# A change to a kernel

A Trainium2 kernel in Tile. Each change is traced through the code before it is run; then its result is given, and at the end why.

## The inputs

From the reference program:

~~~python
D_MODEL = 2048
BATCH = 1
SEQ = 512
DEPTH = 1
N_MIXERS = 3
PLE_DIM = 256
D_FF = 4 * D_MODEL
CHUNK = 64
EPS = 1e-6
GLA_HEADS = 4
GLA_DK = D_MODEL // 2 // GLA_HEADS
GLA_DV = D_MODEL // GLA_HEADS
GLA_GATE_RANK = 16
GLA_GATE_NORM = 16.0
HGRN_EXPAND = 128
HGRN_HEADS = D_MODEL // HGRN_EXPAND
HGRN_DK = HGRN_EXPAND
HGRN_DV = D_MODEL // HGRN_HEADS
SSM_EXPAND = 2
SSM_DINNER = SSM_EXPAND * D_MODEL
SSM_HEADDIM = 64
SSM_HEADS = SSM_DINNER // SSM_HEADDIM
SSM_GROUPS = 8
SSM_STATE = 128
SSM_CONV = 4
SSM_CONV_DIM = SSM_DINNER + 2 * SSM_GROUPS * SSM_STATE
N_GLA = len(range(0, DEPTH, N_MIXERS))
N_HGRN = len(range(1, DEPTH, N_MIXERS))
N_SSM = len(range(2, DEPTH, N_MIXERS))
kernel_name = 'hybrid_gla_hgrn2_mamba2_trunk'
~~~

The reference program's inputs, by name, type and shape:

~~~text
x: float32 [1, 512, 2048]
p: float32 [1, 1, 512, 256]
norm_mix: float32 [1, 2048]
norm_mlp: float32 [1, 2048]
norm_ple: float32 [1, 2048]
norm_final: float32 [2048]
w_up: float32 [1, 2048, 8192]
w_down: float32 [1, 8192, 2048]
w_ple_proj: float32 [1, 256, 2048]
w_ple_gate: float32 [1, 2048, 2048]
gla_w_in: float32 [1, 2048, 6160]
gla_w_gk2: float32 [1, 16, 1024]
gla_b_gk: float32 [1, 1024]
gla_gn: float32 [1, 512]
gla_w_out: float32 [1, 2048, 2048]
hgrn_lb_logits: float32 [1, 2048]
hgrn_w_in: float32 [0, 2048, 8192]
hgrn_gn: float32 [0, 128]
hgrn_w_out: float32 [0, 2048, 2048]
ssm_w_in: float32 [0, 2048, 10304]
ssm_conv_w: float32 [0, 4, 6144]
ssm_conv_b: float32 [0, 6144]
ssm_dt_bias: float32 [0, 64]
ssm_a_log: float32 [0, 64]
ssm_d: float32 [0, 64]
ssm_norm: float32 [0, 4096]
ssm_w_out: float32 [0, 4096, 2048]
~~~

## The kernel

This version passes the check below. Parts that the changes do not touch are left out, as marked.

~~~python
from contextlib import ExitStack
import numpy as np
import concourse.bass as bass
import concourse.tile as tile
from concourse import mybir
from concourse._compat import with_exitstack
F32 = mybir.dt.float32
F32R = mybir.dt.float32r
U8 = mybir.dt.uint8
I32 = mybir.dt.int32
AF = mybir.ActivationFunctionType
ALU = mybir.AluOpType
P = 128
T = 512
D = 2048
DFF = 8192
NK = D // P
NTT = T // P
H = 4
DK = 256
DV = 512
RANK = 16
PLE = 256
EPS = 1e-6
QUARTERS = (16, 4, 1)
REGIONS = ((0, 96), (96, 160), (160, 192))
NKP = NK // 2
HT = T // 2
NG = DFF // 256
SLICES = (4, 3, 3, 3, 3)
PLAIN = (0, 3, 7)
_INS = [
# ... lines 33 to 35 left out
def shape_constants():
# ... lines 37 to 47 left out
    masks.append(np.tile(np.eye(P, dtype=np.float32), (1, NTT)))
    return ident, restart, np.ascontiguousarray(np.concatenate(masks, axis=1))
@with_exitstack
def trunk_kernel(ctx, tc, a, out):
    nc = tc.nc
    const = ctx.enter_context(tc.tile_pool(name="const", bufs=1))
    wpool = ctx.enter_context(tc.tile_pool(name="wpool", bufs=1))
    spool = ctx.enter_context(tc.tile_pool(name="spool", bufs=34))
    small = ctx.enter_context(tc.tile_pool(name="small", bufs=8))
    scope = ExitStack()
    acon = scope.enter_context(tc.tile_pool(name="acon", bufs=1))
    apool = scope.enter_context(tc.tile_pool(name="apool", bufs=2))
    mm = ctx.enter_context(tc.tile_pool(name="mm", bufs=6, space=bass.MemoryType.PSUM))
    at = ctx.enter_context(tc.tile_pool(name="at", bufs=2, space=bass.MemoryType.PSUM))
    dram = ctx.enter_context(tc.tile_pool(name="dram", bufs=1, space=bass.MemoryType.DRAM))
    def slot(shape, name, dtype=F32):
        return spool.tile(shape, dtype, tag="s", name=name)
    def tiny(shape, name):
        return small.tile(shape, F32, tag="tiny", name=name)
    def bank(name):
        return mm.tile([P, 512], F32, tag="mm", name=name)
    def abank(name):
        return at.tile([P, 512], F32, tag="at", name=name)
    ident = const.tile([P, P], F32, name="ident")
    nc.sync.dma_start(ident, a["c_ident"])
    ones = const.tile([P, P], F32, name="ones")
    nc.vector.memset(ones, 1.0)
    VOFF = {}
    vcols = const.tile([P, 64], F32, name="vcols")
    off = 0
    for n in ("norm_mix", "norm_mlp", "norm_ple", "gla_b_gk", "gla_gn"):
        VOFF[n] = off
        off += a[n].shape[1] // P
    vrows = [const.tile([n, P], F32, name=f"vrows{b}") for b, n in enumerate((16, off - 16))]
    for n in VOFF:
        k = a[n].shape[1] // P
        eng, dst = (nc.scalar, vrows[0]) if n == "norm_mix" else (nc.gpsimd, vrows[1][VOFF[n] - 16:VOFF[n] - 16 + k, :])
        eng.dma_start(dst, a[n].rearrange("o (k p) -> (o k) p", p=P))
    def vec_columns(b):
        n, o = ((16, 0), (off - 16, 16))[b]
        ps = bank(f"ps_vec{b}")
        nc.tensor.transpose(out=ps[:, :n], in_=vrows[b], identity=ident[:n, :n])
        nc.vector.tensor_copy(vcols[:, o:o + n], ps[:, :n])
    def vec(n, k):
        return vcols[:, VOFF[n] + k:VOFF[n] + k + 1]
    restart = acon.tile([P, T], F32, name="restart")
    masks = acon.tile([P, 384 * len(QUARTERS) + T], U8, name="masks")
    att_diag = acon.tile([P, T], F32, name="att_diag")
    warm = bank("ps_warm")
    for _ in range(9):
        nc.tensor.matmul(warm[:, :P], lhsT=ones, rhs=ones, start=True, stop=True)
    xT_d = dram.tile([NK, P, T], F32, name="xT_d")
    gated_d = dram.tile([NK, P, T], F32, name="gated_d")
    h_d = dram.tile([NKP, P, 2, T], F32, name="h_d")
    z_d = dram.tile([NG, P, 2, T], F32, name="z_d")
    pp_d = dram.tile([NTT, P, D], F32, name="pp_d")
    wpool.tile([P, 2048], F32, tag="raw", name="raw_size", bufs=3)
    def wtile(shape, tag, name, dtype=F32):
        return wpool.tile(shape, dtype, tag=tag, name=name, bufs={"raw": 3, "whi": 4, "wlo": 4, "ld": 2}[tag])
    def load_w(src, shape, name):
        raw = wtile(shape, "raw", f"raw_{name}")
        nc.sync.dma_start(raw, src)
        hi = wtile(shape, "whi", f"whi_{name}", F32R)
        nc.scalar.copy(hi, raw)
        lo = wtile(shape, "wlo", f"wlo_{name}", F32R)
        nc.vector.tensor_tensor(out=lo, in0=raw, in1=hi.bitcast(F32), op=ALU.subtract)
        return hi, lo
    def w_rows(w, k0, nk, c0, nc_):
        return w[k0 * P:(k0 + nk) * P, c0:c0 + nc_].rearrange("(k p) c -> p k c", p=P)
    def mm3(ps, wa, wb, first, last):
        nc.tensor.matmul(ps, lhsT=wa[0], rhs=wb[0], start=first, stop=False)
        nc.tensor.matmul(ps, lhsT=wa[0], rhs=wb[1], start=False, stop=False)
        nc.tensor.matmul(ps, lhsT=wa[1], rhs=wb[0], start=False, stop=last)
    def hl(t):
        return t[:, 0, :], t[:, 1, :]
    def step(bg):
        if bg is not None:
            next(bg, None)
    def proj_a(w, k0, xs, c0, ncols, evac, bg=None, name="pa"):
        n = len(xs)
        for g in range(ncols // 256):
            pss = [bank(f"ps_{name}{g}_{i}") for i in range(2)]
            for k4 in range(n // 4):
                hi, lo = load_w(w_rows(w, k0 + 4 * k4, 4, c0 + 256 * g, 256), [P, 4, 256], f"{name}{g}_{k4}")
                for kk in range(4):
                    k = 4 * k4 + kk
                    for i in range(2):
                        s = slice(i * P, (i + 1) * P)
                        mm3(pss[i], (hi[:, kk, s], lo[:, kk, s]), hl(xs[k]), k == 0, k == n - 1)
                step(bg)
            for i in range(2):
                evac(2 * g + i, pss[i])
    def proj_b(w, xs, c0, evac, bg=None, name="pb"):
        n = len(xs)
        pss = [bank(f"ps_{name}_{t}") for t in range(NTT)]
# ... lines 143 to 153 left out
    def rstd_of(ssum, n, w, name):
        ms = tiny([P, w], f"ms_{name}")
        nc.vector.tensor_scalar(out=ms, in0=ssum, scalar1=1.0 / n, scalar2=EPS, op0=ALU.mult, op1=ALU.add)
        hb = small.tile([P, w], I32, tag="tiny", name=f"hb_{name}")
# ... lines 158 to 169 left out
    def token_sums(sq, name):
        ps = abank(f"ps_ts_{name}")
        for t in range(NTT):
            nc.tensor.matmul(ps[:, t:t + 1], lhsT=sq[:, t * P:(t + 1) * P], rhs=ones[:, :1], start=True, stop=True)
        return ps[:, :NTT]
    def bcast(r, dst, name):
        dg = slot([P, NTT, P], f"dg_{name}")
        nc.vector.tensor_tensor(
            out=dg, in0=ident.unsqueeze(1).broadcast_to([P, NTT, P]),
            in1=r.unsqueeze(2).broadcast_to([P, NTT, P]), op=ALU.mult)
        ps = abank(f"ps_bc_{name}")
        nc.tensor.matmul(ps, lhsT=ones, rhs=dg.rearrange("p a b -> p (a b)"), start=True, stop=True)
        nc.scalar.copy(dst, ps)
    x2 = a["x"].rearrange("o t d -> (o t) d")
    w_in = a["gla_w_in"].rearrange("o k c -> (o k) c")
    rb = const.tile([P, T], F32, name="rb")
    rtok = const.tile([P, NTT], F32, name="rtok")
    rinv = const.tile([P, NTT], F32, name="rinv")
    ssq = const.tile([P, 8, NTT], F32, name="ssq")
    X = [None] * NK
    def load(shape, name):
        return wtile(shape, "ld", name)
    xc = [None] * (NK // 2)
    def x_load(cc):
        xc[cc] = slot([P, NTT, 256], f"x_{cc}")
        nc.sync.dma_start(xc[cc], x2[:, cc * 256:(cc + 1) * 256].rearrange("(j p) c -> p j c", p=P))
    def x_tile(k):
        ps = abank(f"ps_xT{k}")
        for j in range(NTT):
            nc.tensor.transpose(
                out=ps[:, j * P:(j + 1) * P], in_=xc[k // 2][:, j, (k % 2) * P:(k % 2 + 1) * P], identity=ident)
        if k == 0:
            vec_columns(0)
        xt = slot([P, 2, T], f"X_{k}", F32R)
        nc.scalar.activation(out=xt[:, 0, :], in_=ps, func=AF.Copy, scale=vec("norm_mix", k))
        nc.vector.scalar_tensor_tensor(
            out=xt[:, 1, :], in0=ps, scalar=vec("norm_mix", k), in1=xt[:, 0, :].bitcast(F32),
            op0=ALU.mult, op1=ALU.subtract)
        X[k] = xt
        raw = slot([P, T], f"xr_{k}")
        nc.vector.tensor_copy(raw, ps)
        nc.gpsimd.dma_start(xT_d[k], raw)
    def x_squares(cc):
        junk = slot([P, NTT, 256], f"xsq_{cc}")
        for j in range(NTT):
            nc.scalar.activation(
                out=junk[:, j, :], in_=xc[cc][:, j, :], func=AF.Square, accum_out=ssq[:, cc, j:j + 1])
# ... lines 217 to 221 left out
    def evac_q(h):
        q[h] = slot([P, 2, T], f"q_{h}")
        def f(i, ps):
            nc.vector.scalar_tensor_tensor(
                out=q[h][:, i, :], in0=ps, scalar=DK ** -0.5, in1=rb, op0=ALU.mult, op1=ALU.mult)
        return f
    def evac_k(h):
        k_[h] = slot([P, 2, T], f"k_{h}")
        def f(i, ps):
            nc.vector.tensor_tensor(out=k_[h][:, i, :], in0=ps, in1=rb, op=ALU.mult)
        return f
    ps_lr = bank("ps_lr")
    pss = [bank(f"ps_qk0_{i}") for i in range(4)]
    wqk = [None] * (NK // 4)
    def qk_weights(k4):
        wqk[k4] = [
            load_w(w_rows(w_in, 4 * k4, 4, 1024 * b, 256), [P, 4, 256], f"qk0_{b}_{k4}") for b in range(2)]
    def low_rank(k):
        wt = ws[k // 8][:, k % 8, :]
        if k:
            nc.tensor.matmul(ps_lr[:96, :], lhsT=wt[:, :96], rhs=X[k][:, 1, :], start=False, stop=False)
        nc.tensor.matmul(ps_lr, lhsT=wt, rhs=X[k][:, 0, :], start=k == 0, stop=k == NK - 1)
        if not k:
            nc.tensor.matmul(ps_lr[:96, :], lhsT=wt[:, :96], rhs=X[k][:, 1, :], start=False, stop=False)
    x_load(0)
    x_tile(0)
    qk_weights(0)
    x_tile(1)
    x_load(1)
    x_squares(0)
    ready = 2
    for k in range(NK):
        if k % 4 == 1 and k < NK - 3:
            qk_weights(k // 4 + 1)
        for i in range(4):
            hi, lo = wqk[k // 4][i // 2]
            s = slice((i % 2) * P, (i % 2 + 1) * P)
            mm3(pss[i], (hi[:, k % 4, s], lo[:, k % 4, s]), hl(X[k]), k == 0, k == NK - 1)
        if k == 0:
            vec_columns(1)
            lr_raw = slot([P, NK, RANK], "lr_raw")
            nc.scalar.dma_start(lr_raw, w_in[:, 6144:6160].rearrange("(k p) c -> p k c", p=P))
            ws = []
            for b in range(2):
                t = slot([P, NK // 2, P], f"lr_w{b}", F32R)
                nc.vector.memset(t.bitcast(F32), 0.0)
                nc.vector.tensor_copy(t, t.bitcast(F32))
                src = lr_raw[:, b * 8:(b + 1) * 8, :]
                for o in (0, 32, 64):
                    nc.scalar.copy(t[:, :, o:o + RANK], src)
                nc.vector.tensor_tensor(out=t[:, :, 96:96 + RANK], in0=src, in1=t[:, :, 0:RANK].bitcast(F32), op=ALU.subtract)
                ws.append(t)
        if k > 1:
            low_rank(k - 2)
        for _ in range(2):
            if ready < NK:
                if ready % 2 == 0 and ready // 2 + 1 < NK // 2:
                    x_load(ready // 2 + 1)
                x_tile(ready)
                if ready % 2:
                    x_squares(ready // 2)
                ready += 1
        if k == 2:
            w2_raw = slot([P, 1024], "w2_raw")
            nc.gpsimd.memset(w2_raw, 0.0)
            for b in (0, 32, 64, 96):
                nc.gpsimd.dma_start(w2_raw[b:b + RANK, :], a["gla_w_gk2"].rearrange("o r c -> (o r) c"))
            W2 = slot([P, 1024], "W2", F32R)
            nc.scalar.copy(W2, w2_raw)
            nc.vector.tensor_tensor(out=W2[64:96, :], in0=w2_raw[64:96, :], in1=W2[64:96, :].bitcast(F32), op=ALU.subtract)
            nc.gpsimd.dma_start(restart, a["c_restart"])
            nc.gpsimd.memset(att_diag, 0.0)
            nm = a["c_masks"].shape[1]
            for o in range(0, nm, 1024):
                w = min(1024, nm - o)
                mf = slot([P, w], f"mask_f{o}")
                nc.gpsimd.dma_start(mf, a["c_masks"][:, o:o + w])
                nc.gpsimd.tensor_copy(masks[:, o:o + w], mf)
        if k == NK - 4:
            ssum = tiny([P, NTT], "ssum_x")
            nc.vector.tensor_reduce(out=ssum, in_=ssq.rearrange("p c j -> p j c"), axis=mybir.AxisListType.X, op=ALU.add)
            r = rstd_of(ssum, D, NTT, "x")
            nc.vector.tensor_copy(rtok, r)
# ... lines 305 to 312 left out
    L = slot([P, T], "L", F32R)
# ... lines 314 to 340 left out
    AH = [None] * 3
    def scores(h):
# ... lines 343 to 356 left out
        ps = abank(f"ps_l64_{h}")
# ... lines 358 to 362 left out
        def put64():
            nc.vector.tensor_copy(
                att_diag.rearrange("p (j t) -> p j t", t=P)[:64, :, 64:],
                ps[:64, :256].rearrange("p (j t) -> p j t", t=64))
        def make(n):
# ... lines 368 to 379 left out
            qt = apool.tile([P, 2, NTT, 192], F32, tag="qt", name=f"qt_{h}_{n}")
            def region(i):
                a, b = REGIONS[i]
                return qt.rearrange("p d j x -> p (d j) x")[:, :, a:b].rearrange(
                    "p g (b f t) -> p g b f t", f=3 - i, t=n)
            def later(x, i):
                return x.rearrange("p d (g b f t) -> p (d g) b f t", g=NTT, f=4, t=n)[:, :, :, i + 1:, :]
# ... lines 387 to 394 left out
        def use(n, kt, qt):
            pss = [abank(f"ps_l{n}_{h}_{b}") for b in range(2)]
            for j in range(NTT):
                for d in range(2):
                    nc.tensor.matmul(
                        pss[j // 2][:, (j % 2) * 192:(j % 2 + 1) * 192], lhsT=kt[:, d, j * P:(j + 1) * P],
                        rhs=qt[:, d, j, :], start=d == 0, stop=d == 1)
            return pss
        def put(n, pss):
            m0 = 384 * QUARTERS.index(n)
            for b in range(2):
                for i, (x, y) in enumerate(REGIONS):
                    def cut(t):
                        return t.rearrange("p (g x) -> p g x", g=2)[:, :, x:y].rearrange(
                            "p g (b f t) -> p g b f t", f=3 - i, t=n)
                    nc.vector.copy_predicated(
                        out=att_diag[:, b * 256:(b + 1) * 256].rearrange(
                            "p (g b f t) -> p g b f t", g=2, f=4, t=n)[:, :, :, i + 1:, :],
                        mask=cut(masks[:, m0:m0 + 384]), data=cut(pss[b][:, :384]))
# ... lines 414 to 446 left out
        def off(dst, sj, t0, nt):
            for d in range(2):
                nc.tensor.matmul(
                    dst, lhsT=ek[:, d, sj * P:(sj + 1) * P], rhs=eq[:, d, t0 * P:(t0 + nt) * P],
                    start=d == 0, stop=d == 1)
# ... lines 452 to 473 left out
    G = [None] * H
    def evac_v(h):
        v[h] = [None] * NTT
        def f(t, ps):
            r = rtok[:, t:t + 1]
            if t == NTT - 1:
                vt = slot([P, DV], f"v_{h}_{t}")
                nc.scalar.activation(out=vt, in_=ps, func=AF.Copy, scale=r)
            else:
                vt = slot([P, 2, DV], f"v_{h}_{t}", F32R)
                nc.scalar.activation(out=vt[:, 0, :], in_=ps, func=AF.Copy, scale=r)
                nc.vector.scalar_tensor_tensor(
                    out=vt[:, 1, :], in0=ps, scalar=r, in1=vt[:, 0, :].bitcast(F32), op0=ALU.mult, op1=ALU.subtract)
            v[h][t] = vt
# ... lines 488 to 490 left out
        def f(i, ps):
            g = G[h][i // 2]
            nc.vector.tensor_tensor(out=g[:, i % 2, :], in0=ps, in1=rb, op=ALU.mult)
            if i % 2:
                sg = slot([P, 2, T], f"sg_{h}_{i // 2}")
                nc.scalar.activation(out=sg, in_=g, func=AF.Sigmoid)
                for b in range(2):
                    nc.vector.scalar_tensor_tensor(
                        out=g[:, b, :], in0=sg[:, b, :], scalar=vec("gla_gn", i - 1 + b), in1=g[:, b, :],
                        op0=ALU.mult, op1=ALU.mult)
        return f
    GH = [None] * NK
    def load_gated(i):
        raw = slot([P, T], f"gr_{i}")
        nc.gpsimd.dma_start(raw, gated_d[i])
        split_gated(i, raw)
    def split_gated(i, src):
        t = slot([P, 2, T], f"GH_{i}", F32R)
        nc.scalar.copy(t[:, 0, :], src)
        nc.vector.tensor_tensor(out=t[:, 1, :], in0=src, in1=t[:, 0, :].bitcast(F32), op=ALU.subtract)
        GH[i] = t
# ... lines 512 to 541 left out
    def chain(*gens):
        for g in gens:
            if g is not None:
                yield from g
    def drain(g):
        for _ in g:
            pass
    for h in range(H):
        if h:
# ... lines 551 to 554 left out
            bg = scores(h)
        else:
            bg = chain(decay(h), scores(h))
        proj_b(w_in, X, 2048 + 512 * h, evac_v(h), bg, f"v{h}")
# ... lines 559 to 561 left out
    for i in range(12):
        load_gated(i)
        step(bg)
    drain(bg)
    scope.close()
    mpool = ctx.enter_context(tc.tile_pool(name="mpool", bufs=1))
    def spare_tile(shape, name):
        return mpool.tile(shape, F32, tag="d", name=name)
    def temp(name):
        return spare_tile([P, T], name)
    def wide(name):
        return mpool.tile([P, 8, HT], F32, tag="w", name=name)
    acc2 = mpool.tile([P, T], F32, tag="acc2", name="acc2")
    def add_squares(src, name, first):
        if first:
            nc.scalar.activation(out=acc2, in_=src, func=AF.Square)
        else:
            sq = temp(f"sq_{name}")
            nc.scalar.activation(out=sq, in_=src, func=AF.Square)
            nc.vector.tensor_tensor(out=acc2, in0=acc2, in1=sq, op=ALU.add)
    S3, S1, R2, R4, A11, A12, A22 = range(7)
    spare = {}
    def operand_slots(kp, name):
        sums_ = [slot([P, 4, HT], f"{name}S{p}_{kp}", F32R) for p in range(2)]
        if kp % 2 == 0:
            b_ = [slot([P, 4, HT], f"{name}A{p}_{kp}", F32R) for p in range(2)]
            spare[name] = b_
            runs = [[(0, 3, b_[p][:, 0:3, :])] for p in range(2)]
        else:
            e = slot([P, 4, HT], f"{name}A_{kp}", F32R)
            b_ = spare[name]
            runs = [[(0, 2, e[:, 2 * p:2 * p + 2, :]), (2, 1, b_[p][:, 3:4, :])] for p in range(2)]
# ... lines 594 to 598 left out
    def operands(kp, u, d, name):
        sums_, runs, ops = operand_slots(kp, name)
        ub = u.rearrange("p k (h t) -> p (k h) t", h=2)
        nc.vector.tensor_tensor(out=d[:, 0:2, :], in0=ub[:, 0:2, :], in1=ub[:, 1:4:2, :], op=ALU.subtract)
        nc.vector.tensor_tensor(out=d[:, 2, :], in0=ub[:, 0, :], in1=d[:, 1, :], op=ALU.subtract)
        nc.vector.tensor_tensor(out=d[:, 3, :], in0=ub[:, 2, :], in1=d[:, 2, :], op=ALU.subtract)
        nc.scalar.copy(sums_[0], d)
        nc.vector.tensor_tensor(out=sums_[1], in0=d, in1=sums_[0].bitcast(F32), op=ALU.subtract)
        for (o, n, hi), (_, _, lo) in zip(*runs):
            for first, m, blk in ((0, 1, 0), (1, 1, 2), (2, 1, 3)) if n < 3 else ((0, 1, 0), (1, 2, 2)):
                if not o <= first < o + n:
                    continue
                src = ub[:, blk:blk + m, :]
                f = first - o
                nc.scalar.copy(hi[:, f:f + m, :], src)
                nc.vector.tensor_tensor(
                    out=lo[:, f:f + m, :], in0=src, in1=hi[:, f:f + m, :].bitcast(F32), op=ALU.subtract)
        return ops
    late = {}
    XOPS = [None] * NKP
    def evac_out(i, ps):
        kp = i // 2
        if i % 2 == 0:
            late["x"] = load([P, 2, T], f"xres_{kp}")
            nc.gpsimd.dma_start(late["x"], xT_d[i:i + 2].rearrange("k p t -> p k t"))
            if kp == 5:
                late["s"] = wtile([P, 2, 2, T], "raw", "u_late")
            if kp in (5, 6):
                late["u"] = late["s"][:, kp - 5, :, :]
            else:
                late["w"] = wide(f"u_{kp}")
                late["u"] = late["w"][:, 0:4, :].rearrange("p (a h) t -> p a (h t)", a=2)
            late[kp] = late["u"]
        h = late["x"][:, i % 2, :]
        nc.vector.tensor_tensor(out=h, in0=ps, in1=h, op=ALU.add)
        nc.vector.scalar_tensor_tensor(
            out=late["u"][:, i % 2, :], in0=h, scalar=vec("norm_mlp", i), in1=rb, op0=ALU.mult, op1=ALU.mult)
        add_squares(h, f"mlp_{i}", i == 0)
        if i % 2:
            nc.gpsimd.dma_start(h_d[kp], late["x"])
            if kp < 5:
                XOPS[kp] = operands(kp, late["u"], late["w"][:, 4:8, :], "X")
    w_out = a["gla_w_out"].rearrange("o k c -> (o k) c")
    proj_a(w_out, 0, GH, 0, D, evac_out, None, "wo")
    for kp in (5, 6, 7):
        XOPS[kp] = operands(kp, late[kp], late["w"][:, 4:8, :], "X")
    f2 = mpool.tile([P, T], F32, tag="f2", name="f2")
    g2 = mpool.tile([P, T], F32, tag="g2", name="g2")
    def rest_of_scale():
        ssum = token_sums(acc2, "mlp")
        ms = tiny([P, NTT], "ms2")
        nc.vector.tensor_scalar(out=ms, in0=ssum, scalar1=1.0 / D, scalar2=EPS, op0=ALU.mult, op1=ALU.add)
        r = rstd_of(ssum, D, NTT, "mlp")
        f = tiny([P, NTT], "f")
        nc.vector.tensor_tensor(out=f, in0=r, in1=rinv, op=ALU.mult)
        ft = tiny([P, NTT], "ft")
        nc.vector.tensor_tensor(out=ft, in0=f, in1=f, op=ALU.mult)
        bcast(ft, f2, "f2")
        gi_ = tiny([P, NTT], "gi")
        nc.vector.tensor_tensor(out=gi_, in0=ms, in1=r, op=ALU.mult)
        nc.vector.tensor_tensor(out=gi_, in0=gi_, in1=rtok, op=ALU.mult)
        gt = tiny([P, NTT], "gt")
        nc.vector.tensor_tensor(out=gt, in0=gi_, in1=gi_, op=ALU.mult)
        bcast(gt, g2, "g2")
    w_up = a["w_up"].rearrange("o k c -> (o k) c")
    w_dn = a["w_down"].rearrange("o k c -> (o k) c")
    B11, T1, T3, B22, B21, T2, T4 = range(1, 8)
    PRODUCTS = ((A11, B11), (R2, T2), (S3, T3), (S1, T1), (A12, B21), (R4, B22), (A22, T4))
    BANK = ((0, 0), (0, 1), (1, 0), (1, 1), (2, 0), (2, 1), (3, 0))
    def group_banks(g, name):
        out_ = []
        for b in range(4):
            pool, tag = (at, "at") if g % 2 and b > 1 else (mm, "mm")
            out_.append(pool.tile([P, 2, HT], F32, tag=tag, name=f"ps_{name}_{b}"))
        return out_
    def chunk_sums(w, k4, g, name):
        raw = wtile([P, 2, 8, P], "raw", f"raw_{name}")
        rows = raw.rearrange("p q (k b n) c -> p (q k) b (n c)", k=2, b=2)
        nc.sync.dma_start(rows[:, :, 0, :], w_rows(w, 4 * k4, 4, 256 * g, 256))
        tc.keep_in_program_order(nc.vector.tensor_tensor(
            out=raw[:, :, 2:4, :], in0=raw[:, :, 1:5:3, :], in1=raw[:, :, 0:1, :].broadcast_to([P, 2, 2, P]),
            op=ALU.add))
        nc.vector.tensor_tensor(out=raw[:, :, 6, :], in0=raw[:, :, 2, :], in1=raw[:, :, 4, :], op=ALU.add)
        nc.vector.tensor_tensor(out=raw[:, :, 7, :], in0=raw[:, :, 6, :], in1=raw[:, :, 5, :], op=ALU.add)
        return raw
    def chunk(ps, raw, k4, xops, first, last, name):
        for q_ in range(2):
            hi = wtile([P, 8, P], "whi", f"whi_{name}_{q_}", F32R)
            nc.scalar.copy(hi[:, 1:8, :], raw[:, q_, 1:8, :])
            lo = wtile([P, 8, P], "wlo", f"wlo_{name}_{q_}", F32R)
            nc.vector.tensor_tensor(
                out=lo[:, 1:8, :], in0=raw[:, q_, 1:8, :], in1=hi[:, 1:8, :].bitcast(F32), op=ALU.subtract)
            for n, (xa, wb) in enumerate(PRODUCTS):
                b, half = BANK[n]
                xh, xl = xops[2 * k4 + q_][xa]
                dst = ps[b][:, half, :]
                nc.tensor.matmul(
                    dst, lhsT=hi[:, wb, :], rhs=xh, start=first and q_ == 0 and half == 0, stop=False)
                nc.tensor.matmul(dst, lhsT=hi[:, wb, :], rhs=xl, start=False, stop=False)
                nc.tensor.matmul(
                    dst, lhsT=lo[:, wb, :], rhs=xh, start=False, stop=last and q_ == 1 and (b == 3 or half == 1))
    def combine(ps, name):
        e = wide(f"e_{name}")
        nc.scalar.copy(e[:, 4, :], ps[0][:, 0, :])
        nc.vector.tensor_tensor(out=e[:, 7, :], in0=ps[0][:, 1, :], in1=e[:, 4, :], op=ALU.subtract)
        nc.vector.tensor_tensor(out=e[:, 6, :], in0=e[:, 7, :], in1=ps[1][:, 0, :], op=ALU.subtract)
        nc.vector.tensor_tensor(
            out=e[:, 3:6:2, :], in0=ps[1][:, 1:2, :].broadcast_to([P, 2, HT]), in1=e[:, 6:8, :], op=ALU.add)
        nc.vector.tensor_tensor(out=e[:, 0:3:2, :], in0=ps[2], in1=e[:, 4:6, :], op=ALU.add)
        nc.vector.tensor_tensor(out=e[:, 1, :], in0=ps[3][:, 0, :], in1=e[:, 6, :], op=ALU.subtract)
        return e[:, 0:4, :].rearrange("p (f h) t -> p f (h t)", f=2)
    def hidden(g, ps):
        z = combine(ps, f"up{g}")
        nc.scalar.activation(out=z, in_=z, func=AF.Relu)
        nc.scalar.activation(out=z, in_=z, func=AF.Square)
        for f in range(2):
            nc.gpsimd.dma_start(z_d[g, :, f, :], z[:, 1 - f, :])
    def residual_in(s_, g):
        hs = load([P, 2, T], f"h_{s_}_{g}")
        nc.gpsimd.dma_start(hs, h_d[g])
        if s_ == 0:
            nc.vector.tensor_tensor(out=hs, in0=hs, in1=g2.unsqueeze(1).broadcast_to([P, 2, T]), op=ALU.mult)
        return hs
    def residual_out(s_, g, hs):
        if s_ == len(SLICES) - 1:
            nc.vector.tensor_tensor(out=hs, in0=hs, in1=f2.unsqueeze(1).broadcast_to([P, 2, T]), op=ALU.mult)
        nc.gpsimd.dma_start(h_d[g], hs)
    def add_slice(s_, g, ps):
        z = combine(ps, f"dn{s_}_{g}")
        hs = residual_in(s_, g)
        for f in range(2):
            nc.vector.tensor_tensor(out=hs[:, f, :], in0=hs[:, f, :], in1=z[:, 1 - f, :], op=ALU.add)
        residual_out(s_, g, hs)
    ZOPS = [None] * NG
    ZH = [None] * (2 * NG)
    def hidden_operands(kp, u, d):
        ub = u.rearrange("p k (h t) -> p (k h) t", h=2)
        uh, ul, dh, dl = (slot([P, 4, HT], f"Z{n}_{kp}", F32R) for n in ("h", "l", "dh", "dl"))
        nc.scalar.copy(uh, ub)
        nc.vector.tensor_tensor(out=d[:, 0:2, :], in0=ub[:, 0:2, :], in1=ub[:, 1:4:2, :], op=ALU.subtract)
        nc.vector.tensor_tensor(out=d[:, 2, :], in0=ub[:, 0, :], in1=d[:, 1, :], op=ALU.subtract)
        nc.vector.tensor_tensor(out=d[:, 3, :], in0=ub[:, 2, :], in1=d[:, 2, :], op=ALU.subtract)
        nc.scalar.copy(dh, d)
        nc.vector.tensor_tensor(out=ul, in0=ub, in1=uh.bitcast(F32), op=ALU.subtract)
        nc.vector.tensor_tensor(out=dl, in0=d, in1=dh.bitcast(F32), op=ALU.subtract)
        ZOPS[kp] = [(dh[:, o, :], dl[:, o, :]) for o in range(4)] + [(uh[:, o, :], ul[:, o, :]) for o in (0, 2, 3)]
        for k in range(2):
            ZH[2 * kp + k] = [t[:, 2 * k:2 * k + 2, :].rearrange("p h t -> p (h t)") for t in (uh, ul)]
    def plain_chunk(ps, k4, g, first, last, name):
        hi, lo = load_w(w_rows(w_dn, 4 * k4, 4, 256 * g, 256), [P, 4, 256], name)
        for kk in range(4):
            for i in range(2):
                s = slice(i * P, (i + 1) * P)
                mm3(ps[i], (hi[:, kk, s], lo[:, kk, s]), ZH[4 * k4 + kk], first and kk == 0, last and kk == 3)
    def add_plain(s_, g, ps):
        hs = residual_in(s_, g)
        for i in range(2):
            nc.vector.tensor_tensor(out=hs[:, i, :], in0=hs[:, i, :], in1=ps[i], op=ALU.add)
        residual_out(s_, g, hs)
    built = [0]
    def build(kc):
        for kp in (2 * kc, 2 * kc + 1):
            u = load([P, 2, T], f"z_{kp}")
            nc.gpsimd.dma_start(u, z_d[kp])
            d = spare_tile([P, 4, HT], f"zd_{kp}")
            hidden_operands(kp, u, d)
    def build_to(n):
        while built[0] < min(n, NG // 2):
            build(built[0])
            built[0] += 1
    todo = []
    def flush():
        while todo:
            todo.pop(0)()
    w_pp = a["w_ple_proj"].rearrange("o k c -> (o k) c")
    PT = []
    def embedding():
        p_raw = slot([P, NTT, PLE], "p_raw")
        nc.gpsimd.dma_start(p_raw, a["p"].rearrange("l o (j p) c -> p (l o j) c", p=P))
        for k in range(PLE // P):
            ps = bank(f"ps_pT{k}")
            for j in range(NTT):
                nc.tensor.transpose(
                    out=ps[:, j * P:(j + 1) * P], in_=p_raw[:, j, k * P:(k + 1) * P], identity=ident)
            t = slot([P, 2, T], f"PT_{k}", F32R)
            nc.scalar.copy(t[:, 0, :], ps)
            nc.vector.tensor_tensor(out=t[:, 1, :], in0=ps, in1=t[:, 0, :].bitcast(F32), op=ALU.subtract)
            PT.append(t)
    def project_embedding(gi):
        hi, lo = load_w(w_rows(w_pp, 0, 2, 512 * gi, 512), [P, 2, 512], f"wp{gi}")
        for t2 in range(NTT // 2):
            o = load([P, 2, 512], f"pp_{gi}_{t2}")
            for t in range(2):
                ts_ = slice((2 * t2 + t) * P, (2 * t2 + t + 1) * P)
                ps = bank(f"ps_ple{gi}_{t2}_{t}")
                for k in range(2):
                    mm3(ps, (PT[k][:, 0, ts_], PT[k][:, 1, ts_]), (hi[:, k, :], lo[:, k, :]), k == 0, k == 1)
                nc.scalar.copy(o[:, t, :], ps)
            nc.gpsimd.dma_start(
                pp_d[2 * t2:2 * t2 + 2, :, 512 * gi:512 * gi + 512].rearrange("t p c -> p t c"), o)
    work = []
    for g in range(NG):
        for k4 in range(NK // 4):
            work.append((0, g, k4, k4 == 0, k4 == NK // 4 - 1))
    c0 = 0
    for s_, nc_ in enumerate(SLICES):
        for g in range(NKP):
            for j in range(nc_):
                work.append((1 + s_, g, c0 + j, j == 0, j == nc_ - 1))
        c0 += nc_
    def raw_of(n):
        if n >= len(work):
            return None
        stage, g, k4, _, _ = work[n]
        if stage == 0:
            return chunk_sums(w_up, k4, g, f"up{g}_{k4}")
        if g not in PLAIN:
            return chunk_sums(w_dn, k4, g, f"dn{g}_{k4}")
    raw_next = raw_of(0)
    ps = None
    for n, (stage, g, k4, first, last) in enumerate(work):
        raw, raw_next = raw_next, raw_of(n + 1)
        s_ = stage - 1
        if stage == 0:
            name = f"up{g}"
            if first:
                ps = group_banks(g, name)
            chunk(ps, raw, k4, XOPS, first, last, f"{name}_{k4}")
            if g == 0 and k4 == 2:
                rest_of_scale()
            if g == NG - 1 and k4 == 0:
                embedding()
        else:
            end = sum(SLICES[:stage])
            if s_ == 0 and g == 0 and first:
                for i in range(4):
                    build_to(i // 2 + 1)
                    project_embedding(i)
            if g == 0:
                build_to(k4 + 1)
            name = f"d{s_}_{g}"
            if g in PLAIN:
                if first:
                    ps = [bank(f"ps_{name}_{i}") for i in range(2)]
                plain_chunk(ps, k4, g, first, last, f"{name}_{k4}")
            else:
                if first:
                    ps = group_banks(g not in (1, 5), name)
                chunk(ps, raw, k4, ZOPS, first, last, f"{name}_{k4}")
            if g == 2 and last and 8 * (SLICES[s_] + 1) <= 34:
                build_to(end + 1)
        if todo and not first:
            flush()
        if last:
            if stage == 0:
                todo.append(lambda g=g, ps=ps: hidden(g, ps))
            else:
                todo.append(lambda s_=s_, g=g, ps=ps: (add_plain if g in PLAIN else add_slice)(s_, g, ps))
    flush()
    turn = [0]
    def temp(name):
        turn[0] += 1
        return spare_tile([P, T], name) if turn[0] % 2 else mpool.tile([P, T], F32, tag="w", name=name)
    U = [None] * NK
    h1 = [None] * NKP
    r3 = const.tile([P, NTT], F32, name="r3")
    acc2 = mpool.tile([P, T], F32, tag="acc2", name="acc3")
    def h_of(i):
        return h1[i // 2][:, i % 2, :]
    def residual(kp):
        h1[kp] = slot([P, 2, T], f"hf_{kp}")
        nc.gpsimd.dma_start(h1[kp], h_d[kp])
        for i in (2 * kp, 2 * kp + 1):
            t = slot([P, 2, T], f"U_{i}", F32R)
            nc.scalar.activation(out=t[:, 0, :], in_=h_of(i), func=AF.Copy, scale=vec("norm_ple", i))
            nc.vector.scalar_tensor_tensor(
                out=t[:, 1, :], in0=h_of(i), scalar=vec("norm_ple", i), in1=t[:, 0, :].bitcast(F32),
                op0=ALU.mult, op1=ALU.subtract)
            U[i] = t
            if i == 0:
                nc.scalar.activation(out=acc2, in_=h_of(i), func=AF.Square)
            else:
                sq = temp(f"sq_ple_{i}")
                nc.scalar.activation(out=sq, in_=h_of(i), func=AF.Square)
                nc.vector.tensor_tensor(out=acc2, in0=acc2, in1=sq, op=ALU.add)
    nf = [slot([P, 1024], f"nf_{b}") for b in range(2)]
    for b in range(2):
# ... lines 886 to 889 left out
    ssf = const.tile([P, NTT, 5], F32, name="ssf")
    GROUPS = ((0, 512), (512, 512), (1024, 512), (1536, 256), (1792, 256))
    def embed(t, gi):
        c0, w = GROUPS[gi]
        ts_ = slice(t * P, (t + 1) * P)
        pp = load([P, w], f"ppr{t}_{gi}")
        tc.keep_in_program_order(nc.gpsimd.dma_start(pp, pp_d[t, :, c0:c0 + w]))
        ph = abank(f"ps_h{t}_{gi}")
        for j in range(w // P):
            nc.tensor.transpose(out=ph[:, j * P:(j + 1) * P], in_=h_of(c0 // P + j)[:, ts_], identity=ident)
        return pp, ph[:, :w]
    def finish(t, gi, psg, pp, ph):
        c0, w = GROUPS[gi]
        sg = temp(f"gate{t}_{gi}")
        nc.scalar.activation(out=sg[:, :w], in_=psg[:, :w], func=AF.Sigmoid, scale=r3[:, t:t + 1])
        nc.vector.tensor_tensor(out=sg[:, :w], in0=sg[:, :w], in1=pp, op=ALU.mult)
        d = hn[t][c0 // 1024][:, c0 % 1024:c0 % 1024 + w]
        nc.vector.tensor_tensor(out=d, in0=sg[:, :w], in1=ph, op=ALU.add)
        nc.scalar.activation(out=sg[:, :w], in_=d, func=AF.Square, accum_out=ssf[:, t, gi:gi + 1])
        nc.vector.tensor_tensor(out=d, in0=d, in1=nf[c0 // 1024][:, c0 % 1024:c0 % 1024 + w], op=ALU.mult)
    for gi, (c0, w) in enumerate(GROUPS):
# ... lines 911 to 948 left out
def kernel(**inputs):
# ... lines 950 to 954 left out
    def give(name, arr):
        arr = np.ascontiguousarray(arr)
        arrays[f"in_{name}"] = arr
        aps[name] = nc.dram_tensor(
            f"in_{name}", arr.shape, mybir.dt.from_np(arr.dtype), kind="ExternalInput").ap()
# ... lines 960 to 963 left out
    out = nc.dram_tensor("out_0", (T, D), F32, kind="ExternalOutput").ap()
# ... lines 965 to 969 left out
~~~

## The check

Each version is built for the chip and then run in the instruction-level simulator with its race detector on. The run must end, and the outputs must be finite and agree with the reference within bounds. A version can fail by a data race, a semaphore race, a deadlock, NaN or inf, wrong values, a read of memory that it has not written, or a refusal by the build. The simulator fills memory that was never written with NaN and refuses most reads of bytes that still belong to an earlier tile. Tile gives a tile its slot at its first write; tiles of one tag take their slots in the order in which the code first writes them, while other ready work may be reordered; a deadlock over slots is found when the kernel is built.

## Change 1, to the kernel above

~~~diff
--- before.py
+++ after.py
@@ -100,6 +100,7 @@
     gated_d = dram.tile([NK, P, T], F32, name="gated_d")
     h_d = dram.tile([NKP, P, 2, T], F32, name="h_d")
     z_d = dram.tile([NG, P, 2, T], F32, name="z_d")
+    zd_d = dram.tile([NG, P, 4, HT], F32, name="zd_d")
     pp_d = dram.tile([NTT, P, D], F32, name="pp_d")
     wpool.tile([P, 2048], F32, tag="raw", name="raw_size", bufs=3)
     def wtile(shape, tag, name, dtype=F32):
@@ -248,6 +249,7 @@
     qk_weights(0)
     x_tile(1)
     x_load(1)
+    x_load(2)
     x_squares(0)
     ready = 2
     for k in range(NK):
@@ -275,8 +277,8 @@
             low_rank(k - 2)
         for _ in range(2):
             if ready < NK:
-                if ready % 2 == 0 and ready // 2 + 1 < NK // 2:
-                    x_load(ready // 2 + 1)
+                if ready % 2 == 0 and ready // 2 + 2 < NK // 2:
+                    x_load(ready // 2 + 2)
                 x_tile(ready)
                 if ready % 2:
                     x_squares(ready // 2)
@@ -565,13 +567,13 @@
     drain(bg)
     scope.close()
     mpool = ctx.enter_context(tc.tile_pool(name="mpool", bufs=1))
-    def spare_tile(shape, name):
-        return mpool.tile(shape, F32, tag="d", name=name)
     def temp(name):
-        return spare_tile([P, T], name)
+        return mpool.tile([P, T], F32, tag="d", name=name)
     def wide(name):
         return mpool.tile([P, 8, HT], F32, tag="w", name=name)
     acc2 = mpool.tile([P, T], F32, tag="acc2", name="acc2")
+    def load2(shape, name):
+        return mpool.tile(shape, F32, tag="ld2", name=name)
     def add_squares(src, name, first):
         if first:
             nc.scalar.activation(out=acc2, in_=src, func=AF.Square)
@@ -614,35 +616,75 @@
                 nc.vector.tensor_tensor(
                     out=lo[:, f:f + m, :], in0=src, in1=hi[:, f:f + m, :].bitcast(F32), op=ALU.subtract)
         return ops
+    w_up = a["w_up"].rearrange("o k c -> (o k) c")
+    w_dn = a["w_down"].rearrange("o k c -> (o k) c")
+    B11, T1, T3, B22, B21, T2, T4 = range(1, 8)
+    PRODUCTS = ((A11, B11), (R2, T2), (S3, T3), (S1, T1), (A12, B21), (R4, B22), (A22, T4))
+    BANK = ((0, 0), (0, 1), (1, 0), (1, 1), (2, 0), (2, 1), (3, 0))
+    def chunk_sums(w, k4, g, name):
+        raw = wtile([P, 2, 8, P], "raw", f"raw_{name}")
+        rows = raw.rearrange("p q (k b n) c -> p (q k) b (n c)", k=2, b=2)
+        nc.sync.dma_start(rows[:, :, 0, :], w_rows(w, 4 * k4, 4, 256 * g, 256))
+        tc.keep_in_program_order(nc.vector.tensor_tensor(
+            out=raw[:, :, 2:4, :], in0=raw[:, :, 1:5:3, :], in1=raw[:, :, 0:1, :].broadcast_to([P, 2, 2, P]),
+            op=ALU.add))
+        nc.vector.tensor_tensor(out=raw[:, :, 6, :], in0=raw[:, :, 2, :], in1=raw[:, :, 4, :], op=ALU.add)
+        nc.vector.tensor_tensor(out=raw[:, :, 7, :], in0=raw[:, :, 6, :], in1=raw[:, :, 5, :], op=ALU.add)
+        return raw
+    work = []
+    for g in range(NG):
+        for k4 in range(NK // 4):
+            work.append((0, g, k4, k4 == 0, k4 == NK // 4 - 1))
+    c0 = 0
+    for s_, nc_ in enumerate(SLICES):
+        for g in range(NKP):
+            for j in range(nc_):
+                work.append((1 + s_, g, c0 + j, j == 0, j == nc_ - 1))
+        c0 += nc_
+    def raw_of(n):
+        if n >= len(work):
+            return None
+        stage, g, k4, _, _ = work[n]
+        if stage == 0:
+            return chunk_sums(w_up, k4, g, f"up{g}_{k4}")
+        if g not in PLAIN:
+            return chunk_sums(w_dn, k4, g, f"dn{g}_{k4}")
     late = {}
     XOPS = [None] * NKP
+    first_raw = []
+    def scale_out(i, h):
+        nc.vector.scalar_tensor_tensor(
+            out=late["u"][:, i % 2, :], in0=h, scalar=vec("norm_mlp", i), in1=rb, op0=ALU.mult, op1=ALU.mult)
     def evac_out(i, ps):
         kp = i // 2
         if i % 2 == 0:
-            late["x"] = load([P, 2, T], f"xres_{kp}")
+            late["x"] = (load2 if kp == 5 else load)([P, 2, T], f"xres_{kp}")
             nc.gpsimd.dma_start(late["x"], xT_d[i:i + 2].rearrange("k p t -> p k t"))
-            if kp == 5:
-                late["s"] = wtile([P, 2, 2, T], "raw", "u_late")
             if kp in (5, 6):
-                late["u"] = late["s"][:, kp - 5, :, :]
+                late["u"] = late["x"]
             else:
                 late["w"] = wide(f"u_{kp}")
                 late["u"] = late["w"][:, 0:4, :].rearrange("p (a h) t -> p a (h t)", a=2)
             late[kp] = late["u"]
         h = late["x"][:, i % 2, :]
         nc.vector.tensor_tensor(out=h, in0=ps, in1=h, op=ALU.add)
-        nc.vector.scalar_tensor_tensor(
-            out=late["u"][:, i % 2, :], in0=h, scalar=vec("norm_mlp", i), in1=rb, op0=ALU.mult, op1=ALU.mult)
         add_squares(h, f"mlp_{i}", i == 0)
+        if kp not in (5, 6):
+            scale_out(i, h)
         if i % 2:
             nc.gpsimd.dma_start(h_d[kp], late["x"])
+            if kp in (5, 6):
+                for j in range(2):
+                    scale_out(i - 1 + j, late["x"][:, j, :])
+            if i == 13:
+                first_raw.append(raw_of(0))
             if kp < 5:
                 XOPS[kp] = operands(kp, late["u"], late["w"][:, 4:8, :], "X")
     w_out = a["gla_w_out"].rearrange("o k c -> (o k) c")
     proj_a(w_out, 0, GH, 0, D, evac_out, None, "wo")
     for kp in (5, 6, 7):
         XOPS[kp] = operands(kp, late[kp], late["w"][:, 4:8, :], "X")
-    f2 = mpool.tile([P, T], F32, tag="f2", name="f2")
+    F2 = []
     g2 = mpool.tile([P, T], F32, tag="g2", name="g2")
     def rest_of_scale():
         ssum = token_sums(acc2, "mlp")
@@ -653,34 +695,20 @@
         nc.vector.tensor_tensor(out=f, in0=r, in1=rinv, op=ALU.mult)
         ft = tiny([P, NTT], "ft")
         nc.vector.tensor_tensor(out=ft, in0=f, in1=f, op=ALU.mult)
-        bcast(ft, f2, "f2")
+        F2.append(mpool.tile([P, T], F32, tag="acc2", name="f2"))
+        bcast(ft, F2[0], "f2")
         gi_ = tiny([P, NTT], "gi")
         nc.vector.tensor_tensor(out=gi_, in0=ms, in1=r, op=ALU.mult)
         nc.vector.tensor_tensor(out=gi_, in0=gi_, in1=rtok, op=ALU.mult)
         gt = tiny([P, NTT], "gt")
         nc.vector.tensor_tensor(out=gt, in0=gi_, in1=gi_, op=ALU.mult)
         bcast(gt, g2, "g2")
-    w_up = a["w_up"].rearrange("o k c -> (o k) c")
-    w_dn = a["w_down"].rearrange("o k c -> (o k) c")
-    B11, T1, T3, B22, B21, T2, T4 = range(1, 8)
-    PRODUCTS = ((A11, B11), (R2, T2), (S3, T3), (S1, T1), (A12, B21), (R4, B22), (A22, T4))
-    BANK = ((0, 0), (0, 1), (1, 0), (1, 1), (2, 0), (2, 1), (3, 0))
     def group_banks(g, name):
         out_ = []
         for b in range(4):
             pool, tag = (at, "at") if g % 2 and b > 1 else (mm, "mm")
             out_.append(pool.tile([P, 2, HT], F32, tag=tag, name=f"ps_{name}_{b}"))
         return out_
-    def chunk_sums(w, k4, g, name):
-        raw = wtile([P, 2, 8, P], "raw", f"raw_{name}")
-        rows = raw.rearrange("p q (k b n) c -> p (q k) b (n c)", k=2, b=2)
-        nc.sync.dma_start(rows[:, :, 0, :], w_rows(w, 4 * k4, 4, 256 * g, 256))
-        tc.keep_in_program_order(nc.vector.tensor_tensor(
-            out=raw[:, :, 2:4, :], in0=raw[:, :, 1:5:3, :], in1=raw[:, :, 0:1, :].broadcast_to([P, 2, 2, P]),
-            op=ALU.add))
-        nc.vector.tensor_tensor(out=raw[:, :, 6, :], in0=raw[:, :, 2, :], in1=raw[:, :, 4, :], op=ALU.add)
-        nc.vector.tensor_tensor(out=raw[:, :, 7, :], in0=raw[:, :, 6, :], in1=raw[:, :, 5, :], op=ALU.add)
-        return raw
     def chunk(ps, raw, k4, xops, first, last, name):
         for q_ in range(2):
             hi = wtile([P, 8, P], "whi", f"whi_{name}_{q_}", F32R)
@@ -706,13 +734,16 @@
             out=e[:, 3:6:2, :], in0=ps[1][:, 1:2, :].broadcast_to([P, 2, HT]), in1=e[:, 6:8, :], op=ALU.add)
         nc.vector.tensor_tensor(out=e[:, 0:3:2, :], in0=ps[2], in1=e[:, 4:6, :], op=ALU.add)
         nc.vector.tensor_tensor(out=e[:, 1, :], in0=ps[3][:, 0, :], in1=e[:, 6, :], op=ALU.subtract)
-        return e[:, 0:4, :].rearrange("p (f h) t -> p f (h t)", f=2)
+        return e, e[:, 0:4, :].rearrange("p (f h) t -> p f (h t)", f=2)
     def hidden(g, ps):
-        z = combine(ps, f"up{g}")
+        e, z = combine(ps, f"up{g}")
         nc.scalar.activation(out=z, in_=z, func=AF.Relu)
         nc.scalar.activation(out=z, in_=z, func=AF.Square)
         for f in range(2):
             nc.gpsimd.dma_start(z_d[g, :, f, :], z[:, 1 - f, :])
+        for o, x, y in ((4, 2, 3), (5, 3, 1), (6, 2, 5), (7, 0, 6)):
+            nc.vector.tensor_tensor(out=e[:, o, :], in0=e[:, x, :], in1=e[:, y, :], op=ALU.subtract)
+        nc.gpsimd.dma_start(zd_d[g], e[:, 4:8, :])
     def residual_in(s_, g):
         hs = load([P, 2, T], f"h_{s_}_{g}")
         nc.gpsimd.dma_start(hs, h_d[g])
@@ -721,29 +752,23 @@
         return hs
     def residual_out(s_, g, hs):
         if s_ == len(SLICES) - 1:
-            nc.vector.tensor_tensor(out=hs, in0=hs, in1=f2.unsqueeze(1).broadcast_to([P, 2, T]), op=ALU.mult)
+            nc.vector.tensor_tensor(out=hs, in0=hs, in1=F2[0].unsqueeze(1).broadcast_to([P, 2, T]), op=ALU.mult)
         nc.gpsimd.dma_start(h_d[g], hs)
     def add_slice(s_, g, ps):
-        z = combine(ps, f"dn{s_}_{g}")
+        _, z = combine(ps, f"dn{s_}_{g}")
         hs = residual_in(s_, g)
         for f in range(2):
             nc.vector.tensor_tensor(out=hs[:, f, :], in0=hs[:, f, :], in1=z[:, 1 - f, :], op=ALU.add)
         residual_out(s_, g, hs)
     ZOPS = [None] * NG
     ZH = [None] * (2 * NG)
-    def hidden_operands(kp, u, d):
-        ub = u.rearrange("p k (h t) -> p (k h) t", h=2)
-        uh, ul, dh, dl = (slot([P, 4, HT], f"Z{n}_{kp}", F32R) for n in ("h", "l", "dh", "dl"))
-        nc.scalar.copy(uh, ub)
-        nc.vector.tensor_tensor(out=d[:, 0:2, :], in0=ub[:, 0:2, :], in1=ub[:, 1:4:2, :], op=ALU.subtract)
-        nc.vector.tensor_tensor(out=d[:, 2, :], in0=ub[:, 0, :], in1=d[:, 1, :], op=ALU.subtract)
-        nc.vector.tensor_tensor(out=d[:, 3, :], in0=ub[:, 2, :], in1=d[:, 2, :], op=ALU.subtract)
-        nc.scalar.copy(dh, d)
-        nc.vector.tensor_tensor(out=ul, in0=ub, in1=uh.bitcast(F32), op=ALU.subtract)
-        nc.vector.tensor_tensor(out=dl, in0=d, in1=dh.bitcast(F32), op=ALU.subtract)
-        ZOPS[kp] = [(dh[:, o, :], dl[:, o, :]) for o in range(4)] + [(uh[:, o, :], ul[:, o, :]) for o in (0, 2, 3)]
-        for k in range(2):
-            ZH[2 * kp + k] = [t[:, 2 * k:2 * k + 2, :].rearrange("p h t -> p (h t)") for t in (uh, ul)]
+    def split(src, kp, name):
+        x = (load if (kp % 2) ^ (name == "u") else load2)([P, 4, HT], f"z{name}_{kp}")
+        nc.gpsimd.dma_start(x, src)
+        h, l = (slot([P, 4, HT], f"Z{name}{n}_{kp}", F32R) for n in ("h", "l"))
+        nc.scalar.copy(h, x)
+        nc.vector.tensor_tensor(out=l, in0=x, in1=h.bitcast(F32), op=ALU.subtract)
+        return h, l
     def plain_chunk(ps, k4, g, first, last, name):
         hi, lo = load_w(w_rows(w_dn, 4 * k4, 4, 256 * g, 256), [P, 4, 256], name)
         for kk in range(4):
@@ -755,17 +780,21 @@
         for i in range(2):
             nc.vector.tensor_tensor(out=hs[:, i, :], in0=hs[:, i, :], in1=ps[i], op=ALU.add)
         residual_out(s_, g, hs)
-    built = [0]
-    def build(kc):
-        for kp in (2 * kc, 2 * kc + 1):
-            u = load([P, 2, T], f"z_{kp}")
-            nc.gpsimd.dma_start(u, z_d[kp])
-            d = spare_tile([P, 4, HT], f"zd_{kp}")
-            hidden_operands(kp, u, d)
+    built = [0, 0]
     def build_to(n):
         while built[0] < min(n, NG // 2):
-            build(built[0])
+            for kp in (2 * built[0], 2 * built[0] + 1):
+                u = split(z_d[kp].rearrange("p k (h t) -> p (k h) t", h=2), kp, "u")
+                ZOPS[kp] = [None] * 4 + [(u[0][:, o, :], u[1][:, o, :]) for o in (0, 2, 3)]
+                for k in range(2):
+                    ZH[2 * kp + k] = [t[:, 2 * k:2 * k + 2, :].rearrange("p h t -> p (h t)") for t in u]
             built[0] += 1
+    def build_sums_to(n):
+        while built[1] < min(n, NG // 2):
+            for kp in (2 * built[1], 2 * built[1] + 1):
+                d = split(zd_d[kp], kp, "d")
+                ZOPS[kp][:4] = [(d[0][:, o, :], d[1][:, o, :]) for o in range(4)]
+            built[1] += 1
     todo = []
     def flush():
         while todo:
@@ -786,35 +815,15 @@
             PT.append(t)
     def project_embedding(gi):
         hi, lo = load_w(w_rows(w_pp, 0, 2, 512 * gi, 512), [P, 2, 512], f"wp{gi}")
-        for t2 in range(NTT // 2):
-            o = load([P, 2, 512], f"pp_{gi}_{t2}")
-            for t in range(2):
-                ts_ = slice((2 * t2 + t) * P, (2 * t2 + t + 1) * P)
-                ps = bank(f"ps_ple{gi}_{t2}_{t}")
-                for k in range(2):
-                    mm3(ps, (PT[k][:, 0, ts_], PT[k][:, 1, ts_]), (hi[:, k, :], lo[:, k, :]), k == 0, k == 1)
-                nc.scalar.copy(o[:, t, :], ps)
-            nc.gpsimd.dma_start(
-                pp_d[2 * t2:2 * t2 + 2, :, 512 * gi:512 * gi + 512].rearrange("t p c -> p t c"), o)
-    work = []
-    for g in range(NG):
-        for k4 in range(NK // 4):
-            work.append((0, g, k4, k4 == 0, k4 == NK // 4 - 1))
-    c0 = 0
-    for s_, nc_ in enumerate(SLICES):
-        for g in range(NKP):
-            for j in range(nc_):
-                work.append((1 + s_, g, c0 + j, j == 0, j == nc_ - 1))
-        c0 += nc_
-    def raw_of(n):
-        if n >= len(work):
-            return None
-        stage, g, k4, _, _ = work[n]
-        if stage == 0:
-            return chunk_sums(w_up, k4, g, f"up{g}_{k4}")
-        if g not in PLAIN:
-            return chunk_sums(w_dn, k4, g, f"dn{g}_{k4}")
-    raw_next = raw_of(0)
+        o = wide(f"pp_{gi}").rearrange("p (a b) t -> p a (b t)", b=2)
+        for t in range(NTT):
+            ts_ = slice(t * P, (t + 1) * P)
+            ps = bank(f"ps_ple{gi}_{t}")
+            for k in range(2):
+                mm3(ps, (PT[k][:, 0, ts_], PT[k][:, 1, ts_]), (hi[:, k, :], lo[:, k, :]), k == 0, k == 1)
+            nc.scalar.copy(o[:, t, :], ps)
+        nc.scalar.dma_start(pp_d[:, :, 512 * gi:512 * gi + 512].rearrange("t p c -> p t c"), o)
+    raw_next = first_raw[0]
     ps = None
     for n, (stage, g, k4, first, last) in enumerate(work):
         raw, raw_next = raw_next, raw_of(n + 1)
@@ -830,23 +839,26 @@
                 embedding()
         else:
             end = sum(SLICES[:stage])
-            if s_ == 0 and g == 0 and first:
-                for i in range(4):
-                    build_to(i // 2 + 1)
-                    project_embedding(i)
             if g == 0:
                 build_to(k4 + 1)
+            if g == 1:
+                build_sums_to(k4 + 1)
             name = f"d{s_}_{g}"
             if g in PLAIN:
                 if first:
                     ps = [bank(f"ps_{name}_{i}") for i in range(2)]
                 plain_chunk(ps, k4, g, first, last, f"{name}_{k4}")
+                if s_ == 0 and g == 0:
+                    build_to(min(k4 + 2, end))
+                    project_embedding(k4)
+                    build_sums_to(k4 + 1)
             else:
                 if first:
                     ps = group_banks(g not in (1, 5), name)
                 chunk(ps, raw, k4, ZOPS, first, last, f"{name}_{k4}")
             if g == 2 and last and 8 * (SLICES[s_] + 1) <= 34:
                 build_to(end + 1)
+                build_sums_to(end + 1)
         if todo and not first:
             flush()
         if last:
@@ -858,7 +870,7 @@
     turn = [0]
     def temp(name):
         turn[0] += 1
-        return spare_tile([P, T], name) if turn[0] % 2 else mpool.tile([P, T], F32, tag="w", name=name)
+        return mpool.tile([P, T], F32, tag="d", name=name) if turn[0] % 2 else mpool.tile([P, T], F32, tag="w", name=name)
     U = [None] * NK
     h1 = [None] * NKP
     r3 = const.tile([P, NTT], F32, name="r3")
~~~

### Trace

1. The diff, in order.
 - `zd_d`: a new DRAM tile [32, 128, 4, 256].
 - `x_load(2)` moves ahead of the loop, and the loop loads `ready // 2 + 2`; tag "s".
 - `spare_tile` goes; tag "d" now holds only [P, T]; new tag "ld2" through `load2`.
 - `chunk_sums`, `work`, `raw_of` and constants move above `evac_out`.
 - `evac_out`: kp 5 uses "ld2", kp 5 and 6 scale in place, and `raw_of(0)` is issued at i == 13.
 - `f2` becomes `F2[0]` under tag "acc2".
 - `combine` returns `e` too; `hidden` writes four differences into e[4:8] and stores them in `zd_d`.
 - `split`, `build_to` and `build_sums_to` replace `hidden_operands` and `build`.
 - `project_embedding` stages in tag "w" and stores from the scalar queue; the calls move after `plain_chunk`.
 - The last `temp` names tag "d" directly.

2. x prefetch. Is each chunk loaded once, before use? Loads 0, 1, 2 precede the loop. At ready = 2 comes chunk 3, at 4 chunk 4, at 10 chunk 7; at 12 the test is 8 < 8, false. `x_tile(ready)` reads chunk ready // 2, always loaded two steps earlier. One more x slot is live; at ready = 10 there are about ten X tiles, three or four x chunks and a few low-rank tiles, below 34.

3. mpool space. Before: d 4 KiB, w 8, acc2 2, f2 2, g2 2, total 18 KiB. After: d 2, w 8, acc2 2, ld2 4, g2 2, total 18 KiB. No growth.

4. `evac_out` in place. Could `h_d` receive scaled data, or the squares see it? For kp 5, i = 10 adds the bank to h and squares it, without scaling. i = 11 does the same, then issues `nc.gpsimd.dma_start(h_d[kp], late["x"])`, and only then `scale_out(i - 1 + j, late["x"][:, j, :])`. The vector write follows the DMA read of the same tile in code, so Tile orders it as write-after-read. Square reads come earlier and are ordered the same way. `late["u"]` is `late["x"]`, so out equals in0 at identical positions, an exact overlay.

5. Do late[5] and late[6] survive until `operands`? xres_5 sits alone in "ld2", whose next tile is zu_1, in stage 1. xres_6 and xres_7 take the two "ld" buffers; xres_4 is freed after its `h_d` store. late[7] is in u_7, whose blocks 4:8 serve as d for kp 5, 6, 7. That wide tile exists by i = 14, before the three calls after `proj_a`. No slot is awaited that frees only later.

6. Early `raw_of(0)`. At i = 13, column group 6 has just ended; up0_0 takes one of three "raw" slots, 8 KiB as `raw_size` has it. Group 7 then needs four raws rotating over the remaining two, each freed by its copy and subtract. Its `keep_in_program_order` add waits on its own DMA, whose slot is freed by earlier loads. `w_up`, `work`, `NKP`, `PLAIN` are bound before the call. The loop takes `first_raw[0]`, then calls `raw_of(1)`; no chunk is duplicated or missed.

7. `F2` under "acc2". Is the sum overwritten before it is read? `token_sums(acc2, "mlp")` is the last reader of the old tile; `nc.scalar.copy(dst, ps)` first writes f2, from a chain that depends on those sums. Next in the tag is acc3, created after the final `flush()`, hence after the last `residual_out`. First writes run acc2, f2, acc3. `F2[0]` is set at g == 0, k4 == 2 of stage 0 and used only in the last slice.

8. The differences. z_d stores `z[:, 1 - f, :]`, so old ub blocks 0, 1, 2, 3 are e blocks 2, 3, 0, 1. Old d0 = ub0 − ub1 = e2 − e3; d1 = ub1 − ub3 = e3 − e1; d2 = ub0 − d1 = e2 − e5; d3 = ub2 − d2 = e0 − e6. The new tuples (4,2,3), (5,3,1), (6,2,5), (7,0,6) match. They follow both in-place activations, and e4 to e7 have had their last reads in `combine`. Both inputs are SBUF tiles over the same 128 partitions. The "w" tile is held until all three stores are done.

9. `split`. Shapes: `z_d[kp]` viewed as [P, 4, 256] merges k (stride 512) with h (256), contiguous; `zd_d[kp]` is [P, 4, HT]. Every group 0 to 31 is written by `hidden`. Group 31 is written after the first builds in code, but slice 0 reads only kp 0 to 7, and kp 31 is read in the last slice. DRAM tile dependencies order the rest. A store's completion matters here, since the Trainium skill's DMA page says two DMAs on one queue are not ordered; these are Tile tiles, so the semaphore wait is generated.

10. Are the sums present when used? `chunk` reads ZOPS indices 0 to 6. In slice 0, g == 0 builds u for k4 + 2 and sums for k4 + 1, so all four chunks are ready before g == 1. In slice 1 (chunks 4 to 6), g == 0 builds u and uses only ZH; g == 1 calls `build_sums_to(k4 + 1)` before each chunk. After g == 2 the next chunk is built for both. In the last slice end + 1 = 17 is clamped to 16. `ZOPS[kp][:4]` is set after `build_to` made the list, in every path.

11. Slots in "s". At the start of stage 1 the 28 X operand tiles and two PT make 30; u of kp 0 and 1 adds 4, making 34. Further ones wait on X operands freed by chunks already issued. Slice 0: 16 u + 16 d = 32, plus PT 2 = 34. At k4 = 3, `project_embedding(3)` precedes the last four d tiles. Slices 1 to 3: 24 + 8 prefetched = 32. At slice 1's g == 0, u of chunk 4 waits for d slots last read at d0_6, earlier in code. No cycle.

12. Could "ld", "ld2", "w" or banks form one? The "ld" user `residual_in` is flushed after the `split` that precedes it; that split needs only "s" slots from earlier chunks. Tag "w" runs pp_0, pp_1, e_up31, pp_2, pp_3; pp tiles free by their stores, independent of hidden(31). Meanwhile mm holds two banks of up31 and two of d0_0, leaving two for `ps_ple`, each evacuated by one copy.

13. `project_embedding`: `wide` viewed as [P, 4, 512] gets four copies, then one store to `pp_d` in matching p, t, c order. A scalar-queue store is a plain HWDGE copy, legal. Reads in `embed` follow as tracked DRAM accesses.

14. `spare_tile` has no printed remaining user; lines 911 to 948 are left out and not guessed at.

15. Weighing: no fault was found. The riskiest new access is the in-place scaling of xres_5 and xres_6 beside the `h_d` store, closed by `scale_out` coming after `dma_start(h_d[kp], late["x"])` on a tracked tile. The tightest count is 34 slots in "s", closed by frees from earlier instructions. The forecast is a pass.

Verdict before the run: it passes the check (chance of passing: 86 in 100).

### Result

The version passed the check.

## Why change 1 passed

A near version deadlocked:

~~~text
DeadlockException: Deadlock detected!
Tile raw_dn2_0_14120 (needed by I-14121, InstDMACopy from kernel.py::627) is waiting for a slot of tag 'raw' of pool 'wpool' (bufs=3); all of that tag's slots are held by raw_dn1_1_13945, raw_dn1_2_14004, raw_dn1_3_14065.
Tile h_0_2_14476 (needed by I-14477, InstDMACopy from kernel.py::749) is waiting for a slot of tag 'ld' of pool 'wpool' (bufs=2); all of that tag's slots are held by h_0_1_14296, zd_7_13939.
[cut]
~~~

From that version to this one:

~~~diff
--- before.py
+++ after.py
@@ -850,5 +850,5 @@
                 plain_chunk(ps, k4, g, first, last, f"{name}_{k4}")
                 if s_ == 0 and g == 0:
-                    build_to(k4 + 2)
+                    build_to(min(k4 + 2, end))
                     project_embedding(k4)
                     build_sums_to(k4 + 1)
~~~

The tight place is tag "s" of `spool`, with `bufs=34`. In slice 0, `end = sum(SLICES[:stage])` is 4, so at k4 = 3 `build_to(min(k4 + 2, end))` stops at four chunks. That makes 16 u tiles and 16 d tiles, 32, plus the two `PT` tiles, which `project_embedding(3)` reads last before the final sums are built.

The near version's `build_to(k4 + 2)` goes to 5 there and adds four u tiles for chunk 4, which are first used in slice 1. Then 20 u and 12 d tiles stand beside `PT`, 34 in all. `build_sums_to(4)` needs four more d tiles, and `PT` yields only two slots, since 20 + 16 = 36. The u tiles of chunks 0 to 3 stay live to the end of slice 0.

The message fits. `zd_7_13939` still holds an "ld" slot, because its split has no "s" slots to write to, and `h_0_2_14476` waits for that tag. The last chunk of group 1 needs those sums. The chunks of `raw_dn1_1` and `raw_dn1_2` read sums that were already built; their adds under `tc.keep_in_program_order` come after the subtract on `zd_7` in code and may wait behind it, which the message does not show. The printed part of the message does not name tag "s".

The rule, from the code and the message: a tag's live tiles must not exceed its `bufs`.

On a chip. No chip run of this version is shown, and a pass in the simulator leaves that open.

The trace in hindsight. Step 11 decided it: 32 tiles plus `PT` make 34, and `project_embedding(3)` precedes the last d tiles.

- Step 10's "builds u for k4 + 2" is false on the last trip: the `min` gives 4, not 5. That clamp is what the pass rests on, and the trace never quotes it.
- Step 11's "u of chunk 4 waits for d slots" holds only for kp 9; kp 8 can take the two slots that `PT` left.
- Step 2's "always loaded two steps earlier" is false for chunk 1, loaded just before the loop.

Step 11's 28 operand tiles come from `operand_slots`, partly left out; step 14 left unseen lines open. The result settles both the slot doubt and the missing `spare_tile`.

To carry over. When builds are moved ahead into a slice loop, count the live tiles of the shared tag on the slice's last trip, including those built for the next slice, against `bufs`; check which line clamps the look-ahead.
